# A change to a kernel

A Trainium2 kernel in raw Bass. Each change is traced through the code before it is run; then its result is given, and at the end why.

## The inputs

From the reference program:

~~~python
D_MODEL = 1024
BATCH = 1
SEQ = 256
DEPTH = 2
GRID_W = 64
CTX_LEN = 256
EPS = 1e-6
N_MOD = 6
CONV_W = 4
RG_HEADS = 6
RG_HEAD_DIM = 128
RG_WIDTH = RG_HEADS * RG_HEAD_DIM
RG_C = 8.0
FN_GROUPS = 4
FN_GROUP_DIM = 64
FN_WIDTH = FN_GROUPS * FN_GROUP_DIM
EVEN_IN = 2 * RG_WIDTH + FN_WIDTH
EVEN_MIX = RG_WIDTH + FN_WIDTH
ML_HEADS = 4
ML_HEAD_DIM = 128
ML_WIDTH = ML_HEADS * ML_HEAD_DIM
ML_CHUNK = 128
ML_N_GATES = 2 * 2 * ML_HEADS
ML_COLS = 4 * ML_WIDTH + ML_N_GATES
MLA_HEADS = 8
MLA_NOPE = 64
MLA_ROPE = 32
MLA_V = 64
MLA_Q_LORA = 384
MLA_KV_LORA = 256
MLA_WIDTH = MLA_HEADS * MLA_V
MLA_COLS = MLA_Q_LORA + MLA_KV_LORA + MLA_ROPE
ODD_IN = ML_COLS + MLA_COLS
ODD_MIX = ML_WIDTH + MLA_WIDTH
ATTN_BLOCK = 128
ROPE_THETA = 10000.0
PEER_HEADS = 8
PEER_KEY_DIM = 256
PEER_N_KEYS = 128
PEER_N_EXPERTS = PEER_N_KEYS * PEER_N_KEYS
PEER_TOPK = 16
PEER_BLOCK = 128
N_EVEN = (DEPTH + 1) // 2
N_ODD = DEPTH // 2
kernel_name = "hybrid_rglru_fnet_mlstm_mla_peer_dit"
~~~

The reference program's inputs, by name, type and shape:

~~~text
x: float32 [1, 256, 1024]
c: float32 [1, 1024]
ctx: float32 [1, 256, 1024]
c_ctx: float32 [1024]
mod_w: float32 [2, 1024, 6144]
mod_b: float32 [2, 6144]
norm_mix_g: float32 [2, 1024]
norm_ffn_g: float32 [2, 1024]
ev_w_in: float32 [1, 1024, 1792]
ev_w_out: float32 [1, 1024, 1024]
rg_conv_w: float32 [1, 4, 768]
rg_conv_b: float32 [1, 768]
rg_wa: float32 [1, 2, 6, 128, 128]
rg_ba: float32 [1, 2, 768]
rg_wx: float32 [1, 2, 6, 128, 128]
rg_bx: float32 [1, 2, 768]
rg_lam: float32 [1, 2, 768]
fn_w: float32 [1, 4, 64, 64]
fn_b: float32 [1, 256]
od_w_in: float32 [1, 1024, 2736]
od_w_out: float32 [1, 1024, 1024]
ml_conv_w: float32 [1, 4, 1024]
ml_conv_b: float32 [1, 1024]
ml_gate_b: float32 [1, 16]
ml_head_g: float32 [1, 512]
mla_q_norm_g: float32 [1, 384]
mla_w_uq: float32 [1, 384, 768]
mla_kv_norm_g: float32 [1, 256]
mla_w_ukv: float32 [1, 256, 1024]
peer_w_q: float32 [2, 1024, 2048]
peer_keys: float32 [2, 2, 8, 128, 128]
peer_u: float32 [2, 16384, 1024]
peer_v: float32 [2, 16384, 1024]
final_g: float32 [1024]
~~~

## The kernel

This version passes the check below. Parts that the changes do not touch are left out, as marked.

~~~python
import math
from contextlib import ExitStack
import concourse.bass as bass
import numpy as np
from concourse import mybir
ALU = mybir.AluOpType
ACT = mybir.ActivationFunctionType
F32 = mybir.dt.float32
I32 = mybir.dt.int32
U32 = mybir.dt.uint32
AX = mybir.AxisListType.X
P = 128
D = 1024
KT = D // P
SEG = 256
T = 2 * SEG
# ... lines 17 to 19 left out
RG_H = 6
# ... lines 21 to 46 left out
COLS, N_COLS = offsets([
    ("cond", KT, 2), ("mod_b", 2, N_MOD * KT), ("norm_g", 2, 2, KT), ("final_g", KT),
    ("rg_conv_w", RG_H, CONV_W), ("rg_conv_b", RG_H), ("rg_ba", 2, RG_H), ("rg_bx", 2, RG_H),
    ("rg_lam", 2, RG_H), ("fn_b", 2), ("ml_conv_w", 8, CONV_W), ("ml_conv_b", 8),
# ... lines 51 to 55 left out
EVEN, N_EVEN = offsets([("rg_w", 2, 2, RG_H, P), ("fn_w", 2, 64)])
# ... lines 57 to 83 left out
    def act_squares(self, act, after=None):
# ... lines 85 to 128 left out
def backbone(nc, hT0, cols_in, consts_in, mod_w, ev_in, ev_out, even_in, od, w_uq,
             w_uk, w_uv, od_out, peer_q, peer_keys, peer_u, peer_v, out):
    with ExitStack() as ctx:
        def sb(name, shape, dt=F32):
            return ctx.enter_context(nc.sbuf_tensor(name, shape, dt))
        phase_sems = []
        def sem(name):
            phase_sems.append(nc.alloc_semaphore(name=name))
            return phase_sems[-1]
        def end_phase():
            nc.clear_and_free_semaphores(phase_sems)
            nc.all_engine_barrier()
            phase_sems.clear()
        ps = ctx.enter_context(nc.psum_tensor("banks", [P, 8, 512], F32))
        hT = sb("hT", [P, KT, T])
        uT = sb("uT", [P, KT, T])
        cols = sb("cols", [P, N_COLS])
        consts = sb("consts", [P, N_CONSTS])
        ones = sb("ones", [P, P])
        modc = sb("modc", [P, 2, N_MOD, KT, 2])
        gain = sb("gain", [P, 2, 2, KT, 2])
        squares = sb("squares", [P, 2, T])
        rms = sb("rms", [P, T])
        weights = sb("weights", [P, KT * sum(n for _, n in ODD_PARTS)])
        def col(name):
            return field(cols, COLS, name)
        def const(name):
            return field(consts, CONSTS, name)
        def view(base, at, *shape):
            n = math.prod(shape)
            names = "abcd"[:len(shape)]
            return base[:, at:at + n].rearrange(
                f"p ({' '.join(names)}) -> p {' '.join(names)}",
                **{x: s for x, s in zip(names, shape)}), at + n
        CHUNK = KT * 4 * P
        w_q = [view(weights, (c + 2) % 4 * CHUNK, KT, 4 * P)[0] for c in range(4)]
        keys, peer_free = view(weights, 4 * CHUNK, PH, 2, NK)
        EARLY = 3
        def load_early(sp_eng, layer, arrived):
            for c in (0, 1):
                sp_eng.dma_start(w_q[c], peer_q[layer, c]).then_inc(arrived, 16)
            sp_eng.dma_start(keys, peer_keys[layer]).then_inc(arrived, 16)
        def peer_norm(layer, part, bank):
            n = part.stop - part.start
            return Norm(f"peer{layer}_norm{part.start}", sem, lambda d: hT[:, d, part], squares,
                        ps[:, bank, 0:n], rms[:, part], lambda d: uT[:, d, part], n, KT)
        ident = col("ident")
        loaded = sem("tables_loaded")
        ones_set = sem("ones_set")
        dve_steps = sem("even_dve_steps")
        act_steps = sem("even_act_steps")
        even_stack = ExitStack()
        def esb(name, shape):
            return even_stack.enter_context(nc.sbuf_tensor(name, shape, F32))
        even_w = esb("even_w", [P, N_EVEN])
        silu = esb("silu", [P, KT, 2])
        mod_ring, at = view(weights, 0, MOD_RING, KT, PIECE_J * P)
        w_in_at = at
        w_in, at = view(weights, at, 7, KT, 2 * P)
        mod_rows = esb("mod_rows", [2, 2, PIECE_J * P])
        select = esb("select", [P, 2, 2])
        row_parts = squares
        mixer = esb("even_mixer", [P, 10908])
        at = 0
        xpad, at = view(mixer, at, RG_H, 2, SEG + CONV_W - 1)
        decay_fwd, _ = view(mixer, 0, RG_H, T)
        xc, at = view(mixer, at, RG_H, T)
        gate, at = view(mixer, at, RG_H, T)
        w_out, _ = view(mixer, 0, KT, D)
        xf, at = view(mixer, at, 2, T)
        dft_w, at = view(mixer, at, 2, 2, P)
        sp, at = view(mixer, at, 8, 2 * RG_H)
        half_b, at = view(mixer, at, 2, 2 * RG_H)
        assert at <= 10908 and KT * D <= RG_H * (2 * (SEG + CONV_W - 1) + 2 * T)
        root, at = view(weights, w_in_at, RG_H, T)
        h_fwd, at = view(weights, at, RG_H, T)
        assert at <= w_in_at + (RG_H // 2) * KT * 2 * P
        h_back, at = view(weights, at, RG_H, T)
        decay_back, at = view(weights, at, RG_H, T)
        xw, at = view(weights, at, 4, 2, 2 * P)
# ... lines 209 to 214 stand in the diff
            UNITS0 += [("gate", 0, h, 0), ("gate", 0, h, 1), ("proj", RG_H + 1 + h)]
# ... lines 216 to 227 stand in the diff
        rows_out, rows_taken, mod_turned = sem("mod_rows_out"), sem("mod_rows_taken"), sem("mod_turned")
        w_in_loaded = [sem(f"ev_w_in_loaded{c}") for c in range(7)]
        w_out_loaded = sem("ev_w_out_loaded")
        h_loaded, even_w_loaded = sem("hT_loaded"), sem("even_w_loaded")
        consts_loaded = sem("consts_loaded")
        cond_tanh, silu_ready, mod_ready = sem("cond_tanh"), sem("silu_ready"), sem("mod_ready")
        mix0 = Norm("mix0", sem, lambda d: hT[:, d, :], squares, ps[:, 0, :], rms[:],
                    lambda d: uT[:, d, :], T, KT)
        unit0_out, unit0_taken = sem("even_unit_out"), sem("even_unit_taken")
        pads_set = sem("even_pads_set")
        xc_ready = sem("xc_ready")
        lam_exp, lam_abs, sp_ready = sem("lam_exp"), sem("lam_abs"), sem("softplus_ready")
        roots, root_used = sem("rg_roots"), sem("rg_root_used")
        small_product, dft_w_ready = sem("dft_w_product"), sem("dft_w_ready")
        mix_ready = sem("rg_mix_ready")
        even_out, even_added = sem("even_out_product"), sem("even_added")
        early0 = sem("peer0_weights_arrived")
        norms0 = [peer_norm(0, segs[side], 0) for side in range(2)]
        mod_ps = ps[:, 7, 0:2 * N_MOD * KT * 2]
        rows_ps = [ps[0:2, 5, :], ps[0:2, 6, :]]
        GROUP = RG_H // 2
        with nc.Block() as block:
            @block.sync
# ... lines 251 to 258 stand in the diff
                        piece_loaded[i % MOD_RING], 16)
                sp_eng.dma_start(cols[:], cols_in).then_inc(loaded, 16)
                piece(0)
                piece(1)
                sp_eng.dma_start(hT[:], hT0).then_inc(h_loaded, 16)
                piece(2)
                piece(3)
                for c in range(7):
                    sp_eng.dma_start(w_in[:, c], ev_in[c]).then_inc(w_in_loaded[c], 16)
                    if c == 2:
                        sp_eng.dma_start(even_w[:], even_in).then_inc(even_w_loaded, 16)
                    if c == 3:
                        sp_eng.dma_start(consts[:], consts_in).then_inc(consts_loaded, 16)
                for i in range(FIRST, OUT_AT):
                    piece(i)
                sp_eng.wait_ge(mix_ready, RG_H)
                sp_eng.dma_start(w_out, ev_out).then_inc(w_out_loaded, 16)
                sp_eng.wait_ge(unit0_out, unit0["time", 3])
                load_early(sp_eng, 0, early0)
                for i in range(OUT_AT, PIECES):
                    piece(i)
                sp_eng.wait_ge(early0, 16 * EARLY)
            @block.scalar
            def _(act):
                steps = Steps(act, act_steps)
                def take_rows(i):
                    act.wait_ge(rows_out, i + 1)
                    act.activation(mod_rows[:, i % 2], rows_ps[i % 2], ACT.Copy).then_inc(rows_taken, 1)
                act.wait_ge(loaded, 16)
                act.activation(silu[:], col("cond"), ACT.Tanh, scale=0.5).then_inc(cond_tanh, 1)
                act.wait_ge(lam_abs, 1)
                act.activation(sp[:, 1], sp[:, 1], ACT.Exp, scale=-1.0).then_inc(lam_exp, 1)
                take_rows(0)
                take_rows(1)
                act.wait_ge(h_loaded, 16)
                mix0.act_squares(act)
                mix0.act_root(act)
                take_rows(2)
                take_rows(3)
                act.wait_ge(mod_ready, 1)
                mix0.act_affine(act, segs, lambda d, s: gain[:, 0, 0, d, s:s + 1],
                                lambda d, s: modc[:, 0, 0, d, s:s + 1])
                act.wait_ge(pads_set, 1)
                act.wait_ge(sp_ready, 1)
                next_piece = FIRST
                for n, (kind, i, *rest) in enumerate(UNITS0):
                    act.wait_ge(unit0_out, n + 1)
                    bank = ps[:, BANK[n % 4], :]
                    if kind == "proj" and i < RG_H:
                        act.activation(xpad[:, i, :, 2:2 + SEG], bank.rearrange("p (s t) -> p s t", s=2),
                                       ACT.Copy).then_inc(unit0_taken, 1)
                    elif kind == "proj" and i < 2 * RG_H:
                        act.activation(gate[:, i - RG_H], bank, ACT.Gelu_apprx_tanh).then_inc(unit0_taken, 1)
                    elif kind == "proj":
                        act.activation(xf[:, i - 2 * RG_H], bank, ACT.Copy).then_inc(unit0_taken, 1)
                    elif kind == "chan":
                        act.activation(xw[:, i % 4, i // 4], bank[:, 0:2 * P], ACT.Copy).then_inc(unit0_taken, 1)
                    elif kind == "time":
                        act.activation(mixT[:, RG_H + i // 2, segs[i % 2]], bank[:, 0:SEG], ACT.Identity,
                                       bias=col("fn_b")[:, i // 2:i // 2 + 1]).then_inc(unit0_taken, 1)
                    else:
                        d, (h, which) = i, rest
                        c = RG_H * d + h
                        if d == 1 and which == 0:
                            act.wait_ge(root_used, h // GROUP + 1)
                        if which == 0:
                            act.activation(root[:, h], bank, ACT.Tanh, scale=0.5,
                                           bias=half_b[:, 0, c:c + 1]).then_inc(unit0_taken, 1)
                            act.wait_ge(unit0_taken, n + 1)
                            to = decay_fwd if d == 0 else decay_back
                            steps(act.activation(to[:, h], root[:, h], ACT.Exp,
                                                 scale=sp[:, 6, c:c + 1], bias=sp[:, 6, c:c + 1]))
                            steps(act.activation(root[:, h], root[:, h], ACT.Tanh,
                                                 scale=sp[:, 7, c:c + 1], bias=sp[:, 7, c:c + 1]))
                        else:
                            act.activation((h_fwd if d == 0 else h_back)[:, h], bank, ACT.Tanh, scale=0.5,
                                           bias=half_b[:, 1, c:c + 1]).then_inc(unit0_taken, 1)
                            if h % GROUP == GROUP - 1:
                                hs = root[:, h + 1 - GROUP:h + 1]
                                act.activation(hs, hs, ACT.Sqrt, scale=0.25).then_inc(roots, 1)
                    for _ in range(AFTER.get(UNITS0[n], 0)):
                        take_rows(next_piece)
                        next_piece += 1
                for side, norm in enumerate(norms0):
                    if side == 1:
                        act.wait_ge(norms0[0].summed, KT)
                    if side == 0:
                        act.wait_ge(rows_out, OUT_AT)
                    norm.act_squares(act, after=(even_added, KT * side))
                    if side == 1:
                        take_rows(OUT_AT)
                    norm.act_root(act)
                    norm.act_affine(act, [slice(0, SEG)],
                                    lambda d, _: gain[:, 0, 1, d, side:side + 1],
                                    lambda d, _: modc[:, 0, 3, d, side:side + 1])
                for i in range(OUT_AT + 1, PIECES):
                    take_rows(i)
            @block.vector
            def _(dve):
                steps = Steps(dve, dve_steps)
                dve.memset(ones[:], 1.0).then_inc(ones_set, 1)
                steps(dve.memset(select[:], 0.0))
                for c in range(2):
                    dve.memset(select[:, c, c:c + 1], 1.0).then_inc(select_set, 1)
                dve.wait_ge(cond_tanh, 1)
                steps(dve.scalar_tensor_tensor(out=silu[:], in0=silu[:], scalar=1.0, in1=col("cond"),
                                               op0=ALU.add, op1=ALU.mult))
                dve.tensor_scalar(silu[:], silu[:], 0.5, None, ALU.mult).then_inc(silu_ready, 1)
                lam = col("rg_lam").rearrange("p d h -> p (d h)")
                steps(dve.tensor_scalar(sp[:, 0], lam, -1.0, 0.0, ALU.mult, ALU.max))
                dve.scalar_tensor_tensor(out=sp[:, 1], in0=lam, scalar=-1.0, in1=lam, op0=ALU.mult,
                                         op1=ALU.max).then_inc(lam_abs, 1)
                for n, b in enumerate(("rg_ba", "rg_bx")):
                    steps(dve.tensor_scalar(half_b[:, n], col(b).rearrange("p d h -> p (d h)"), 0.5,
                                            None, ALU.mult))
                steps(dve.memset(xpad[:, :, :, 0:2], 0.0))
                steps(dve.memset(dft_w[:], 0.0))
                dve.memset(xpad[:, :, :, 2 + SEG:], 0.0).then_inc(pads_set, 1)
                dve.wait_ge(lam_exp, 1)
                softplus_tail(dve, steps, sp[:, 1], sp[:, 2], sp[:, 3], sp[:, 4])
                steps(dve.tensor_tensor(sp[:, 4], sp[:, 4], sp[:, 0], ALU.add))
                steps(dve.tensor_scalar(sp[:, 6], sp[:, 4], -4.0, None, ALU.mult))
                dve.tensor_scalar(sp[:, 7], sp[:, 4], 2.0, None, ALU.mult).then_inc(sp_ready, 1)
                mix0.dve_mean(dve)
                mix0.dve_scale(dve, steps)
                def take_modulation(layer, which, halves):
                    size = which.stop - which.start
                    at = (layer * N_MOD + which.start) * KT
                    steps(dve.tensor_tensor(
                        modc[:, layer, which].rearrange("p w k s -> p (w k) s"),
                        mod_ps.rearrange("p (a s) -> p a s", s=2)[:, at:at + size * KT],
                        col("mod_b")[:, layer, which.start * KT:which.stop * KT].unsqueeze(2).to_broadcast(
                            [P, size * KT, 2]), ALU.add))
                    for half in halves:
                        dve.scalar_tensor_tensor(
                            out=gain[:, layer, half], in0=modc[:, layer, 3 * half + 1], scalar=1.0,
                            in1=col("norm_g")[:, layer, half].unsqueeze(2).to_broadcast([P, KT, 2]),
                            op0=ALU.add, op1=ALU.mult).then_inc(mod_ready, 1)
                dve.wait_ge(mod_turned, FIRST)
                take_modulation(0, slice(0, 2), (0,))
# ... lines 399 to 407 stand in the diff
                                last = dve.tensor_scalar(row_parts[:, c], mod_ring[:, i % MOD_RING, k],
                                                         silu[:, k, c:c + 1], None, ALU.mult)
                            else:
                                last = dve.scalar_tensor_tensor(
                                    out=row_parts[:, c], in0=mod_ring[:, i % MOD_RING, k],
                                    scalar=silu[:, k, c:c + 1], in1=row_parts[:, c], op0=ALU.mult,
                                    op1=ALU.add)
                            if c == 0:
                                last.then_inc(part0, 1)
# ... lines 417 to 425 stand in the diff
                w = col("rg_conv_w")
                for h in range(RG_H):
                    dve.wait_ge(unit0_taken, unit0["proj", h])
                    at = xc[:, h].rearrange("p (s t) -> p s t", s=2)
                    steps(dve.tensor_scalar(at, xpad[:, h, :, 0:SEG], w[:, h, 0:1],
                                            col("rg_conv_b")[:, h:h + 1], ALU.mult, ALU.add))
                    for i in range(1, CONV_W):
                        last = dve.scalar_tensor_tensor(out=at, in0=xpad[:, h, :, i:i + SEG],
                                                        scalar=w[:, h, i:i + 1], in1=at, op0=ALU.mult,
                                                        op1=ALU.add)
                        if i < CONV_W - 1:
# ... lines 437 to 444 stand in the diff
                    rows = slice(64 * g, 64 * g + 64)
                    dve.tensor_copy(dft_w[rows, :, :, 64 * g:64 * g + 64], small[rows]).then_inc(dft_w_ready, 1)
                def direction(d, group):
                    hs = slice(GROUP * group, GROUP * group + GROUP)
                    state, decay = (h_fwd, decay_fwd) if d == 0 else (h_back, decay_back)
                    dve.wait_ge(unit0_taken, unit0["gate", d, hs.stop - 1, 1])
                    steps(dve.scalar_tensor_tensor(out=state[:, hs], in0=state[:, hs], scalar=1.0,
                                                   in1=xc[:, hs], op0=ALU.add, op1=ALU.mult))
                    dve.wait_ge(roots, 2 * d + group + 1)
                    dve.tensor_tensor(state[:, hs], state[:, hs], root[:, hs], ALU.mult).then_inc(root_used, 1)
                    dve.wait_ge(root_used, 2 * d + group + 1)
                    steps(dve.scalar_tensor_tensor(out=state[:, hs], in0=decay[:, hs], scalar=1.0,
                                                   in1=state[:, hs], op0=ALU.add, op1=ALU.mult))
                    for h in range(hs.start, hs.stop):
                        if d == 0:
                            steps(dve.tensor_tensor_scan(out=state[:, h], data0=decay[:, h],
                                                         data1=state[:, h], initial=0.0,
                                                         op0=ALU.mult, op1=ALU.add))
                        else:
                            for s, first in ((0, 0.0), (1, state[:, h, 0:1])):
                                at = state[:, h, segs[s]][:, ::-1]
# ... lines 466 to 483 stand in the diff
                for side in range(2):
                    for n in range(KT):
                        unit = KT * side + n
                        dve.wait_ge(even_out, unit + 1)
                        dve.scalar_tensor_tensor(
                            out=hT[:, n, segs[side]], in0=ps[:, BANK[unit % 4], 0:SEG],
                            scalar=modc[:, 0, 2, n, side:side + 1], in1=hT[:, n, segs[side]],
                            op0=ALU.mult, op1=ALU.add).then_inc(even_added, 1)
                        if (side, n) == (1, 1):
                            norms0[0].dve_mean(dve)
                        if (side, n) == (1, 3):
                            norms0[0].dve_scale(dve, steps)
                norms0[1].dve_mean(dve)
                norms0[1].dve_scale(dve, steps)
                dve.wait_ge(mod_turned, PIECES)
                take_modulation(1, slice(0, N_MOD), (0, 1))
            @block.tensor
            def _(pe):
                def turn_rows(i):
                    pe.wait_ge(rows_taken, i + 1)
                    for jj in range(PIECE_J):
                        at = 2 * (PIECE_J * i + jj)
                        last = pe.transpose(mod_ps[:, at:at + 2], mod_rows[:, i % 2, jj * P:(jj + 1) * P],
                                            ident[0:2, 0:2])
                    last.then_inc(mod_turned, 1)
# ... lines 509 to 516 stand in the diff
                    else:
                        pe.wait_ge(piece_loaded[i % MOD_RING], 16 * (i // MOD_RING + 1))
                        for k in range(KT):
                            last = pe.matmul(rows_ps[i % 2], silu[:, k], mod_ring[:, i % MOD_RING, k],
                                             start=(k == 0), stop=(k == KT - 1))
                    last.then_inc(rows_out, 1)
                    if i not in (0, FIRST, OUT_AT):
                        turn_rows(i - 1)
                pe.wait_ge(silu_ready, 1)
                pe.wait_ge(select_set, 2)
                for i in range(FIRST):
                    piece(i)
                    if i == 1:
                        pe.wait_ge(ones_set, 1)
                        mix0.pe_sums(pe, ones[:])
                turn_rows(FIRST - 1)
                rg_w = field(even_w, EVEN, "rg_w")
                next_piece = FIRST
                for n, (kind, i, *rest) in enumerate(UNITS0):
                    bank = ps[:, BANK[n % 4], :]
                    if n >= 4:
                        pe.wait_ge(unit0_taken, n - 3)
                    if kind == "proj":
                        if i % 2 == 0:
                            pe.wait_ge(w_in_loaded[i // 2], 16)
                        for k in range(KT):
                            if i == 0:
                                pe.wait_ge(mix0.ready, k + 1)
                            last = pe.matmul(bank, w_in[:, i // 2, k, i % 2 * P:i % 2 * P + P], uT[:, k],
                                             start=(k == 0), stop=(k == KT - 1))
                    elif kind == "gate":
                        h, which = rest
                        if (i, which) == (0, 0):
                            pe.wait_ge(xc_ready, h + 1)
                            pe.wait_ge(even_w_loaded, 16)
                        last = pe.matmul(bank, rg_w[:, which, i, h], xc[:, h], start=True, stop=True)
                    elif kind == "chan":
                        if i == 0:
                            pe.wait_ge(dft_w_ready, 2)
                            pe.wait_ge(unit0_taken, unit0["proj", EV_J - 1])
                        j, tt = i // 4, i % 4
                        last = pe.matmul(bank[:, 0:2 * P], xf[:, j, tt * P:(tt + 1) * P],
                                         dft_w[:, j].rearrange("p m e -> p (m e)"), start=True, stop=True)
                    else:
                        if i == 0:
                            pe.wait_ge(unit0_taken, unit0["chan", 7])
                        j, s = i // 2, i % 2
                        for tl in range(2):
                            for m in range(2):
                                last = pe.matmul(bank[:, 0:SEG], xw[:, 2 * s + tl, j, m * P:(m + 1) * P],
                                                 const("time_dft")[:, m, tl], start=(tl + m == 0),
                                                 stop=(tl + m == 2))
                    last.then_inc(unit0_out, 1)
                    if (kind, i) == ("proj", RG_H + 2):
                        pe.wait_ge(consts_loaded, 16)
                        pe.wait_ge(mix0.mean, 1)
                        for j in range(2):
                            for m in range(2):
                                last = pe.matmul(ps[:, 0, (2 * j + m) * 64:(2 * j + m) * 64 + 64],
                                                 const("chan_dft")[:, m], field(even_w, EVEN, "fn_w")[:, j],
                                                 start=True, stop=True)
                        last.then_inc(small_product, 1)
                    for _ in range(AFTER.get(UNITS0[n], 0)):
                        piece(next_piece)
                        next_piece += 1
                turn_rows(OUT_AT - 1)
                pe.wait_ge(unit0_taken, len(UNITS0))
                pe.wait_ge(w_out_loaded, 16)
                pe.wait_ge(mix_ready, RG_H)
                for side in range(2):
                    for n in range(KT):
                        unit = KT * side + n
                        if unit >= 4:
                            pe.wait_ge(even_added, unit - 3)
                        for k in range(KT):
                            last = pe.matmul(ps[:, BANK[unit % 4], 0:SEG], w_out[:, k, n * P:(n + 1) * P],
                                             mixT[:, k, segs[side]], start=(k == 0), stop=(k == KT - 1))
                        last.then_inc(even_out, 1)
                        if (side, n) == (1, 1):
                            norms0[0].pe_sums(pe, ones[:])
                pe.wait_ge(mod_ready, 2)
                for i in range(OUT_AT, PIECES):
                    piece(i)
                    if i == OUT_AT:
# ... lines 601 to 605 left out
        def peer(layer, first_token, tiles, late=None):
# ... lines 607 to 664 left out
            with nc.Block() as block:
                @block.sync
                def _(sp_eng):
                    for c in (2, 3):
                        sp_eng.dma_start(w_q[c], peer_q[layer, c]).then_inc(w_q_loaded[c - 2], 16)
# ... lines 670 to 1032 left out
        PROJECTED = [(part, i) for part, count in PARTS_IN_ORDER for i in range(count)]
# ... lines 1034 to 1069 left out
        with nc.Block() as block:
            @block.sync
            def _(sp_eng):
                for part, _ in PARTS_IN_ORDER:
                    at = part_at[part]
                    sp_eng.dma_start(od_w[:, at:at + KT * width[part]],
                                     od[:, at:at + KT * width[part]]).then_inc(part_loaded[part], 16)
                sp_eng.dma_start(uv_w[:], w_uv.rearrange("p k h e -> p k (h e)")).then_inc(mla_loaded, 16)
                sp_eng.dma_start(uk_w[:], w_uk).then_inc(mla_loaded, 16)
                sp_eng.dma_start(uq_w[:], w_uq).then_inc(mla_loaded, 16)
                sp_eng.wait_ge(unit_out, unit1["q", ML_H - 1])
                sp_eng.dma_start(w_out2, od_out).then_inc(w_out2_loaded, 16)
                sp_eng.wait_ge(ml_mixed, ML_H)
                sp_eng.wait_ge(att_mixed, MLA_H)
                load_early(sp_eng, 1, early1)
                sp_eng.wait_ge(early1, 16 * EARLY)
# ... lines 1086 to 1551 left out
        with nc.Block() as block:
# ... lines 1553 to 1566 left out
            def _(sp_eng):
                for half in range(2):
                    blocks = slice(4 * half, 4 * half + 4)
                    sp_eng.wait_ge(last_norm.ready, 4 * half + 4)
                    sp_eng.dma_start(out[:, blocks], uT[:, blocks, LAT]).then_inc(stored, 16)
                sp_eng.wait_ge(stored, 32)
# ... lines 1573 to 1612 left out
def lay_out(x, c, ctx, c_ctx, mod_w, mod_b, norm_mix_g, norm_ffn_g, ev_w_in, ev_w_out, rg_conv_w,
# ... lines 1614 to 1626 left out
    put("rg_conv_w", rg_conv_w[0].reshape(CONV_W, RG_H, P).transpose(2, 1, 0))
# ... lines 1628 to 1706 left out
~~~

## The check

Each version is built for the chip and then run in the instruction-level simulator with its race detector on. The run must end, and the outputs must be finite and agree with the reference within bounds. A version can fail by a data race, a semaphore race, a deadlock, NaN or inf, wrong values, a read of memory that it has not written, or a refusal by the build. The simulator fills memory that was never written with NaN and refuses most reads of bytes that still belong to an earlier tile.

## Change 1, to the kernel above

~~~diff
--- before.py
+++ after.py
@@ -209,6 +209,7 @@
         mixT = uT
         segs = [slice(0, SEG), slice(SEG, T)]
         BANK = [1, 2, 3, 4]
+        ON_VECTOR = (5, 7, 9)
         FIRST = 2 * 2
         UNITS0 = [("proj", j) for j in range(RG_H + 1)]
         for h in range(RG_H):
@@ -216,12 +217,10 @@
         UNITS0 += [("proj", EV_J - 1)] + [("chan", n) for n in range(8)] + [("time", n) for n in range(4)]
         UNITS0 += [("gate", 1, h, kind) for h in range(RG_H) for kind in range(2)]
         unit0 = {u: n + 1 for n, u in enumerate(UNITS0)}
-        AFTER = {("proj", RG_H + 1 + i): 1 for i in range(RG_H + 1)}
-        AFTER.update({("chan", 7): 1, ("time", 3): 1, ("gate", 1, 2, 1): 2, ("gate", 1, RG_H - 1, 1): 6})
+        AFTER = {("proj", 6): 2, ("proj", 7): 1, ("proj", 8): 1, ("proj", 9): 1, ("proj", 13): 2,
+                 ("chan", 7): 1, ("time", 3): 2, ("gate", 1, 2, 1): 2, ("gate", 1, RG_H - 1, 1): 5}
         OUT_AT = FIRST + sum(AFTER.values())
         assert OUT_AT >= N_MOD * KT // PIECE_J
-        def on_vector(i):
-            return FIRST <= i < OUT_AT and i % 2 == 1
         part0, part1 = sem("mod_part0"), sem("mod_part1")
         parts_made, select_set = sem("mod_parts_made"), sem("select_set")
         piece_loaded = [sem(f"mod_piece_loaded{r}") for r in range(MOD_RING)]
@@ -251,8 +250,8 @@
             def _(sp_eng):
                 def piece(i):
                     before = i - MOD_RING
-                    if on_vector(before):
-                        sp_eng.wait_ge(parts_made, (before - FIRST) // 2 + 1)
+                    if before in ON_VECTOR:
+                        sp_eng.wait_ge(parts_made, ON_VECTOR.index(before) + 1)
                     elif before >= 0:
                         sp_eng.wait_ge(rows_out, before + 1)
                     sp_eng.dma_start(mod_ring[:, i % MOD_RING], mod_w[i]).then_inc(
@@ -399,9 +398,10 @@
                 def multiply(i, ks):
                     if ks.start == 0:
                         dve.wait_ge(piece_loaded[i % MOD_RING], 16 * (i // MOD_RING + 1))
-                        dve.wait_ge(rows_out, i - 1)
-                        if i == FIRST + 1:
+                        if i == ON_VECTOR[0]:
                             dve.wait_ge(mix0.summed, KT)
+                        else:
+                            dve.wait_ge(rows_out, ON_VECTOR[ON_VECTOR.index(i) - 1] + 1)
                     for k in ks:
                         for c in range(2):
                             if k == 0:
@@ -417,9 +417,9 @@
                             elif k < KT - 1:
                                 last.then_inc(part1, 1)
                         if k < KT - 1:
-                            done = (i - FIRST) // 2 * KT + k + 1
-                            dve.wait_ge(part0, done)
-                            dve.wait_ge(part1, done - (i - FIRST) // 2)
+                            count = ON_VECTOR.index(i)
+                            dve.wait_ge(part0, count * KT + k + 1)
+                            dve.wait_ge(part1, count * (KT - 1) + k + 1)
                     if ks.stop == KT:
                         last.then_inc(parts_made, 1)
                 dve.wait_ge(pads_set, 1)
@@ -437,8 +437,8 @@
                             steps(last)
                     last.then_inc(xc_ready, 1)
                     if 1 <= h < 5:
-                        multiply(FIRST + 1, range(2 * h - 2, 2 * h))
-                multiply(FIRST + 3, range(KT))
+                        multiply(ON_VECTOR[0], range(2 * h - 2, 2 * h))
+                multiply(ON_VECTOR[1], range(KT))
                 dve.wait_ge(small_product, 1)
                 small = ps[:, 0, 0:256].rearrange("p (j m e) -> p j m e", j=2, m=2)
                 for g in range(2):
@@ -466,18 +466,15 @@
                                 steps(dve.tensor_tensor_scan(
                                     out=at, data0=decay[:, h, segs[s]][:, ::-1], data1=at,
                                     initial=first, op0=ALU.mult, op1=ALU.add))
-                on_vector_next = FIRST + 5
                 for d in range(2):
                     for group in range(2):
                         direction(d, group)
-                        multiply(on_vector_next, range(KT))
-                        on_vector_next += 2
+                    if d == 0:
+                        for i in ON_VECTOR[2:]:
+                            multiply(i, range(KT))
                 for h in range(RG_H):
                     steps(dve.tensor_tensor(h_back[:, h], h_back[:, h], h_fwd[:, h], ALU.add))
                     dve.tensor_tensor(mixT[:, h], h_back[:, h], gate[:, h], ALU.mult).then_inc(mix_ready, 1)
-                for i in range(on_vector_next, OUT_AT):
-                    if on_vector(i):
-                        multiply(i, range(KT))
                 dve.wait_ge(mod_turned, OUT_AT)
                 take_modulation(0, slice(2, N_MOD), (1,))
                 dve.wait_ge(mod_ready, 2)
@@ -509,8 +506,8 @@
                 def piece(i):
                     if i >= 2:
                         pe.wait_ge(rows_taken, i - 1)
-                    if on_vector(i):
-                        pe.wait_ge(parts_made, (i - FIRST) // 2 + 1)
+                    if i in ON_VECTOR:
+                        pe.wait_ge(parts_made, ON_VECTOR.index(i) + 1)
                         for c in range(2):
                             last = pe.matmul(rows_ps[i % 2], select[:, c], row_parts[:, c],
                                              start=(c == 0), stop=(c == 1))
~~~

### Trace

1. The hunks, in order.
 - `ON_VECTOR = (5, 7, 9)` is added.
 - `AFTER` is rewritten and `on_vector` removed, so the trip counts of `take_rows` and `piece` change.
 - Sync `piece`: the ring-reuse wait on `parts_made` or `rows_out` is re-indexed.
 - Vector `multiply`: the wait after `piece_loaded` becomes `mix0.summed` for piece 5, else `rows_out` at the previous vector piece + 1. This guards `row_parts`, which is `squares`.
 - The `part0`/`part1` counts are re-indexed.
 - The call for piece 9 moves to after both groups of d=0; piece 5 stays inside the conv loop and piece 7 after it. The later calls and the tail loop are removed.
 - Tensor `piece`: the `parts_made` wait is re-indexed.

2. Sizes. FIRST = 4. The keys of `AFTER` are ("proj",6):2, 7:1, 8:1, 9:1, 13:2, ("chan",7):1, ("time",3):2, ("gate",1,2,1):2, ("gate",1,5,1):5, which sum to 17. OUT_AT = 21. The old sum was 7 + 1 + 1 + 2 + 6 = 17 as well. The assert and every later use of OUT_AT keep their value.
 Do all keys occur in UNITS0? proj 0..6 come first; then per h come gate(0,h,0), gate(0,h,1) and proj 7+h, giving 7..12; then proj EV_J-1. EVEN_IN = 2·768 + 256 = 1792, which is 14 blocks, so EV_J-1 = 13. All nine keys occur.

3. Which pieces follow which unit? proj6: 4, 5. proj7: 6. proj8: 7. proj9: 8. proj13: 9, 10. chan7: 11. time3: 12, 13. gate(1,2,1): 14, 15. gate(1,5,1): 16 to 20. Vector pieces 5, 7 and 9 therefore follow proj6, proj8 and proj13.

4. Does the tensor queue block at piece 5 on vector work that itself needs later tensor work? Piece 5 waits `parts_made >= 1`, after unit proj6 (n=6). The vector engine reaches the end of `multiply(5, …)` at h=4 of the conv loop: `1 <= h < 5`, ranges 0:2, 2:4, 4:6, 6:8. By then the vector waits have been `unit0_taken >= unit0["proj", h]` for h up to 4, that is 5.
 - Those units precede proj6 on the tensor queue, and ACT takes them in order.
 - At proj6 (n=6), ACT takes unit 7 and then calls `take_rows(4)` and `take_rows(5)`, after taking proj 0..5, so the vector counts are met.
 - Piece 5's load waits on ring reuse only. MOD_RING's value is in left-out lines, but pieces 0 to 3 are issued before the w_in loads, and pieces from FIRST are issued after them.
 - `mix0.summed >= KT` comes from `mix0.pe_sums`, issued at piece 1. No cycle.

5. Piece 7, after proj8. Vector: h=5 needs `unit0_taken >= 6`; then `multiply(7)` waits `rows_out >= ON_VECTOR[0]+1` = 6. `rows_out` reaches 6 when piece 5's select matmul completes, since `rows_out` rises once per piece in order. Piece 5 comes earlier on the tensor queue.
 Between piece 5 and piece 7 the tensor queue has gate(0,0,*) (xc_ready 1), proj7, piece 6, gate(0,1,*) (xc_ready 2) and proj8. The xc_ready increments come before `multiply(7)` on vector. Tensor waits `parts_made >= 2`, which vector gives. The units' `unit0_taken` waits come from ACT.
 ACT at proj6 does take_rows(4) and take_rows(5), needing rows_out 5 and 6. Tensor issues pieces 4 and 5 right after unit proj6's increment, so ACT's wait is met, with PE waiting `rows_taken >= i-1` = 4 for piece 5, given by take_rows(3) earlier. Piece 4 needs rows_taken 3.
 `turn_rows(i-1)` follows piece i except for i in (0, FIRST, OUT_AT): after piece 5, turn_rows(4) waits rows_taken 5, given by ACT's take_rows(4). Closed.

6. Does ACT stall elsewhere, with gate units needing vector? gate(1,0,0) waits `root_used >= 1`, given by direction(0,0). That waits gate(0,2,1) and `roots`, all earlier than d=1 units. direction(0,1) needs gate(0,5,1). Both come before `multiply(9)` on vector.
 Now `small_product`: after `multiply(7)` vector waits it. It is issued after unit proj8 (`RG_H + 2` = 8), and in the code it is issued before the `AFTER` loop for that same unit. It waits `consts_loaded` and `mix0.mean`. Consts are loaded at c == 3. Closed.

7. Piece 9, after proj13. Vector does direction(0,0), direction(0,1), then `multiply(9)`, with `rows_out >= 8`. Tensor reaches piece 9 after gates (0,0..5) and proj13. The last tensor item vector needs is gate(0,5,1) taken, and the roots. ACT does these after unit gate(0,5,1), before proj12. Between proj8 and there are piece 7, which is done, piece 8 after proj9, and ACT's take_rows(6), (7), (8).
 Piece 8's load must be issued: the sync queue's piece(i) waits on `before = i - MOD_RING`. If `before` = 5 it needs parts_made 1; 7 needs 2; 9 needs 3. The index counts match the order of `then_inc(parts_made, 1)`. Sync issues in order, and the waited piece is always earlier in both consumers' order. A ring slot for `before` on vector is freed when vector finishes multiplying, hence `parts_made`. The slot is not read by PE for these pieces. Closed.
 Does chan0's `dft_w_ready` depend on piece 9? It precedes direction on vector. No cycle.

8. Sync order around `mix_ready`: pieces up to 20 are issued before `sp_eng.wait_ge(mix_ready, RG_H)`. Piece 20's load needs piece 20-MOD_RING consumed. If MOD_RING is 4 that is piece 16, issued on PE after gate(1,5,1); PE gets there without mix_ready. direction(1,*) is needed by gate(1,3,0) via `root_used` only for d=1 (`h // GROUP + 1` up to 2), which d=0 directions supply. Closed.

9. `row_parts` overlaps `squares`. Its writes by `multiply(5)` are guarded by `mix0.summed`. ACT later writes `squares` in the norms0 squares, at side 0 after `act.wait_ge(rows_out, OUT_AT)`, which covers piece 9's matmul. `row_parts` is overwritten for piece 7 after rows_out 6 and for piece 9 after rows_out 8, each meaning that the preceding select matmul finished. Tensor reads it after `parts_made`, whose increment sits on `last` with k=7, c=1. Is c=0's k=7 write covered? `part0` is incremented with c==0 for every k, but at k=7 the tail `if k < KT - 1` skips the wait. Vector queue is strict FIFO, yet the semaphore on the c=1 instruction is the only one PE holds. Do the PE lines wait on part0? The printed PE lines show only `parts_made`, and the ordering of the c=0, k=7 write is the same pair of instructions as before the change.

10. Question: does the last k's c=0 write then race with PE's read? The two are consecutive instructions on one in-order engine, and the Trainium skill page on PSUM calls the VectorE queue strict FIFO and says engine-attached updates fire on completion. The c=1 instruction finishes after the c=0 one, so `parts_made` covers both.

11. Counts. part0 rises KT=8 per piece: for count=1, k=0 the wait is 9, the ninth c=0 write. part1 rises KT-1=7 per piece: count·7+k+1 = 8. The old value was done - count = 8k-consistent (8·1+1-1 = 8). Equal. Each is met only by the exact writes, in order on one queue.
 At piece 7, k=0, `row_parts` overwrites what piece 5's k=7 wrote; rows_out 6 implies both are complete.

12. Banks. rows_ps uses banks 5 and 6 by i%2. Piece i waits rows_taken i-1, so ACT has read piece i-2. turn_rows writes mod_ps, bank 7; take_modulation reads it after mod_turned 4, 21 and `PIECES`. After `dve.wait_ge(mod_turned, FIRST)`, vector reads bank 7 columns for pieces 0-3.

13. Could PE's next transpose into bank 7, turn_rows(4) after piece 5, collide with that first read? PE reaches piece 5 only after `parts_made` 1, which vector gives after `take_modulation(0, …)`; its reading op also precedes the `mod_ready` ACT waits for before any unit is taken. Piece 4 skips the turn, being FIRST.

14. The tail on ACT: `take_rows(20)` comes after gate(1,5,1), five pieces 16..20 on both sides. PE `turn_rows(20)` follows, needing rows_taken 21. `mod_turned` reaches 21 and vector's wait holds. silu, `mod_ring` and piece_loaded indices are generic in i. Does `mod_ring` overlap anything new? Its view is unchanged, and `early0` loads keep their place, after unit time3.

15. `load_early` writes w_q[0] at chunk 2, w_q[1] at chunk 3, and keys at chunk 4, from `weights` offset 8192 up. That happens after `wait_ge(unit0_out, time3)`, and sync reaches it only after mix_ready 6. mix_ready follows directions on h_back/decay_back, and xw is done at time3. The change moved the multiplies away from just before mix_ready, yet pieces up to 20 live in `mod_ring` at offset 0, whose extent follows MOD_RING.
 The removed trailing multiplies came after mix_ready on vector and touched only `mod_ring`, `row_parts` and `silu`; pieces 11 to 19 odd now go through PE directly, using `silu` guarded by `silu_ready`. Closed.

16. Forecast. The riskiest new access is the reuse of `row_parts` and of ring slots under the irregular tuple. It is closed by `rows_out >= previous + 1` and `ON_VECTOR.index(before) + 1`. The deadlock candidates at pieces 5, 7 and 9 all resolve with vector work that needs only earlier tensor units. No fault was found, so the version is expected to pass; the residual doubt is the unseen MOD_RING value.

Verdict before the run: it passes the check (chance of passing: 88 in 100).

### Result

The version passed the check.

## Why change 1 passed

A near version deadlocked:

~~~text
DeadlockException: Deadlock detected!
simulate(): machine quiescent with 27 timeline(s) still parked — deadlock:
  core 0 I-1199: parked on SemWait { wait: SyncWait { sync_type: semaphore, id: 106, ant_name: Some("mod_parts_made"), wait_mode: sem_ge_imm, wait_value: Some(3), wait_reg: None }, receive_overhead_ns: 29 }
  core 0 I-1687: parked on SemWait { wait: SyncWait { sync_type: semaphore, id: 96, ant_name: Some("barrier_Pool_Activation_PE_DVE_SP_gather"), wait_mode: sem_ge_imm, wait_value: Some(4), wait_reg: None }, receive_overhead_ns: 8 }
[cut]
~~~

From that version to this one:

~~~diff
--- before.py
+++ after.py
@@ -210,5 +210,5 @@
         segs = [slice(0, SEG), slice(SEG, T)]
         BANK = [1, 2, 3, 4]
-        ON_VECTOR = (5, 7, 9, 11, 13)
+        ON_VECTOR = (5, 7, 9)
         FIRST = 2 * 2
         UNITS0 = [("proj", j) for j in range(RG_H + 1)]
@@ -218,6 +218,6 @@
         UNITS0 += [("gate", 1, h, kind) for h in range(RG_H) for kind in range(2)]
         unit0 = {u: n + 1 for n, u in enumerate(UNITS0)}
-        AFTER = {("proj", 6): 2, ("proj", 7): 1, ("proj", 8): 1, ("proj", 9): 1, ("proj", 11): 1, ("proj", 12): 1, ("proj", 13): 1,
-                 ("chan", 7): 1, ("time", 3): 1, ("gate", 1, 2, 1): 2, ("gate", 1, RG_H - 1, 1): 5}
+        AFTER = {("proj", 6): 2, ("proj", 7): 1, ("proj", 8): 1, ("proj", 9): 1, ("proj", 13): 2,
+                 ("chan", 7): 1, ("time", 3): 2, ("gate", 1, 2, 1): 2, ("gate", 1, RG_H - 1, 1): 5}
         OUT_AT = FIRST + sum(AFTER.values())
         assert OUT_AT >= N_MOD * KT // PIECE_J
~~~

The schedule could break most easily at piece 9. The tensor queue stops there at `pe.wait_ge(parts_made, ON_VECTOR.index(i) + 1)`, which is 3. The vector engine makes piece 9 only after both d=0 calls of `direction(d, group)`. The second of those waits `unit0_taken` for `("gate", 0, 5, 1)`, unit 24. So piece 9 must be issued after that unit.

`("proj", 13): 2` in `AFTER` does this. Pieces 4 and 5 follow proj 6, then one piece each follows proj 7, 8 and 9, so proj 13 (unit 26) brings pieces 9 and 10.

The near version has `("proj", 11): 1`, which issues piece 9 after unit 22. The tensor engine then waits for `parts_made` 3 before it can issue units 23 and 24, while the vector engine waits for unit 24 before it starts piece 9. The message's `mod_parts_made` with `wait_value: Some(3)` fits this. The message names no engine, and the sync queue's ring wait can ask for the same value, so the line may come from either queue; from either it says that `parts_made` never reached 3, which is piece 9. The vector engine's wait is not among the printed lines.

The order of the units and the waits comes from the code; the account takes each engine to execute its own waits in order.

On a chip. No chip run of this version is shown, and a pass in the simulator leaves that open.

The trace in hindsight. The forecast was right. No step's conclusion is false, but some details are. Step 7 places `take_rows(6)` after proj8, while `AFTER` places it after proj7, as step 3 has it for piece 6. Step 8 says that `direction(1,*)` is needed by gate(1,3,0), but that unit's `root_used` count comes from the d=0 calls, as the same sentence goes on to say. Neither slip changes the outcome. Step 7 decided it: gate(0,5,1) comes before proj12, so the d=0 directions can finish before the tensor queue reaches piece 9 after proj13. Step 3 supplies that placement. The near version's deadlock bears out step 7. Steps 4, 7, 8 and 15 touch the ring without its depth; `MOD_RING` is in left-out lines, and step 8 takes 4 as a supposition. Steps 9 and 10 infer, from the vector queue's order, that `parts_made` covers the c=0 write at k=7; the pass settles that for the simulator only. The pass also settles step 16's doubt about `MOD_RING` for this check.

To carry over. When pieces of side work are rescheduled between two engines' in-order streams, expand the schedule table to find the unit each handed-over piece follows. Then check that whatever the producing engine's waits before making that piece need from the consuming engine, directly or through other engines, is issued earlier on the consuming engine.
